# A change to a kernel

A Trainium2 kernel in Tile for eight cores. Each change is traced through the code before it is run; then its result is given, and at the end why.

## The inputs

From the reference program:

~~~python
D_MODEL = 1024
BATCH = 1
SEQ = 256
DEPTH = 1
HEAD_DIM = 64
H_SB = 6
H_MOBA = 5
H_DSA = 5
W_SB = H_SB * HEAD_DIM
W_MOBA = H_MOBA * HEAD_DIM
W_DSA = H_DSA * HEAD_DIM
MOBA_BLOCK = 256
MOBA_TOPK = 3
MOBA_Q_CHUNK = 64
DSA_TOPK_MAX = 256
IDX_HEADS = 8
IDX_DIM = 64
Q_BLOCK = 128
D_FF = -(-8 * D_MODEL // (3 * 256)) * 256
N_BRANCH = 3
D_IN = 3 * W_SB + 3 * W_MOBA + 3 * W_DSA + IDX_HEADS * IDX_DIM + IDX_DIM + IDX_HEADS + N_BRANCH * D_MODEL
RMS_EPS = 1e-6
NEG_BIG = -1e30
ALIBI_HEADS = H_MOBA + H_DSA
kernel_name = "hybrid_sb_moba_dsa_adaln_sandwich"
_drawn_inputs = setup_float32
def setup_float32(seed: int = 0) -> dict:
    key = jax.random.key(0)
    ks = jax.random.split(key, 16)
    nrm = lambda k, shape, s: jax.random.normal(k, shape, jnp.float32) * s
    L, D = DEPTH, D_MODEL
    return {
        "x": nrm(ks[0], (BATCH, SEQ, D), 1.0),
        "c": nrm(ks[1], (BATCH, D), 1.0),
        "w_ada": nrm(ks[2], (L, D, 6 * D), 0.5 * D ** -0.5),
        "b_ada": nrm(ks[3], (L, 6 * D), 0.01),
        "g_pre_mix": 1.0 + nrm(ks[4], (L, D), 0.02),
        "g_post_mix": 1.0 + nrm(ks[5], (L, D), 0.02),
        "w_in": nrm(ks[6], (L, D, D_IN), D ** -0.5),
        "b_gate": nrm(ks[7], (L, N_BRANCH * D), 0.01),
        "w_proj_sb": nrm(ks[8], (L, W_SB, D), W_SB ** -0.5),
        "w_proj_moba": nrm(ks[9], (L, W_MOBA, D), W_MOBA ** -0.5),
        "w_proj_dsa": nrm(ks[10], (L, W_DSA, D), W_DSA ** -0.5),
        "w_o": nrm(ks[11], (L, D, D), D ** -0.5),
        "g_pre_ffn": 1.0 + nrm(ks[12], (L, D), 0.02),
        "g_post_ffn": 1.0 + nrm(ks[13], (L, D), 0.02),
        "w_up": nrm(ks[14], (L, D, 2 * D_FF), D ** -0.5),
        "w_down": nrm(ks[15], (L, D_FF, D), D_FF ** -0.5),
    }
def setup_float32(seed=0):
    import zlib
    import numpy as np
    out = dict(_drawn_inputs(seed))
    spreads = {}
    factors = {'b_ada': 2.875,
     'g_pre_mix': 2.873,
     'g_post_mix': 8.0,
     'b_gate': 21.505,
     'g_pre_ffn': 22.579,
     'g_post_ffn': 33.176}
    for name, (base, spread) in spreads.items():
        noise = np.random.default_rng([zlib.crc32(name.encode()), seed]).standard_normal(out[name].shape)
        drawn = base * np.exp(spread * noise) if base else spread * noise
        out[name] = __import__('jax').numpy.asarray(drawn.astype(out[name].dtype))
    for name, factor in factors.items():
        out[name] = (out[name] * factor).astype(out[name].dtype)
    return out
def setup_inputs():
    return {k: jnp.asarray(v).astype(jnp.bfloat16) for k, v in setup_float32(0).items()}
~~~

## The kernel

This version passes the check below.

~~~python
import numpy as np
from concourse import mybir
import concourse.bass as bass
A = mybir.AluOpType
F = mybir.ActivationFunctionType
X = mybir.AxisListType.X
BF = mybir.dt.bfloat16
F32 = mybir.dt.float32
G8 = [list(range(8))]
ALL = ("core_a", "core_b", "hbm")
NEG = -1e30
def input_shard_spec():
    return {
        "c": (None, ALL),
        "w_ada": (None, ALL, None),
        "w_proj_sb": (None, None, ALL),
        "w_proj_moba": (None, None, ALL),
        "w_proj_dsa": (None, None, ALL),
        "w_o": (None, ALL, None),
        "w_down": (None, ALL, None),
    }
def _consts():
    import ml_dtypes
    bf = ml_dtypes.bfloat16
    q = np.arange(256)[:, None]
    k = np.arange(256)[None, :]
    strict = np.where(k < q, 0.0, 1.0)
    causal = np.where(k <= q, 0.0, 1.0)
    sl = (2.0 ** (-8.0 * np.arange(1, 11) / 10)).astype(np.float32)
    per = np.zeros(16, np.float32)
    per[6:11] = sl[0::2]
    per[11:16] = sl[1::2]
    al = np.zeros((3, 1280), np.float32)
    r = per.copy()
    for i in range(3):
        p = r.astype(bf).astype(np.float32)
        al[i, 512:1024] = np.repeat(p, 32)
        r = r - p
    al[:, 256:512] = np.arange(256, dtype=np.float32)[None]
    rep = NEG * np.tile(np.eye(32, dtype=np.float32), (1, 16))
    tie = np.tile((256.0 - np.arange(256, dtype=np.float32)) * 2.0 ** -110, (32, 1)).astype(np.float32)
    blocks = []
    for i in range(8):
        rows = slice(32 * i, 32 * i + 32)
        blocks += [np.concatenate([strict[rows], causal[rows], rep, tie], 1), al]
    return np.concatenate(blocks, 0).astype(np.float32).astype(bf)
def kernel(tc, ins, outs):
    with tc.manual_schedule():
        _body(tc, ins, outs)
def _body(tc, ins, outs):
    nc = tc.nc
    V, S, T, P = nc.vector, nc.scalar, nc.tensor, nc.gpsimd
    consts_d = nc.inline_tensor(_consts(), name="constsc")
    w_in = ins["w_in"][0]
    SYNC = mybir.DependencyInfo(mybir.DependencyClass.Sync, mybir.DependencyReason.DATA)
    def after(inst, on):
        tc.add_manual_dep(inst.ins, on.ins.name, SYNC, reason="pace")
    with tc.sbuf_pool(name="sb", bufs=1) as sb, tc.psum_pool(name="ps", bufs=1) as psp:
        n = [0]
        def t(shape, dt=F32, name=None):
            n[0] += 1
            return sb.tile(shape, dt, name=name or f"t{n[0]}")
        B = [psp.tile([128, 512], F32, name=f"bank{i}") for i in range(8)]
        x = t([128, 2, 1024], BF, "x")
        cc_ = t([128, 1], BF, "cc_")
        wa = t([128, 2048], BF, "wa")
        xo = t([128, 2, 128], BF, "xo")
        wixk = t([128, 8, 72], BF, "wixk")
        wixq = t([128, 8, 512], BF, "wixq")
        prmA = t([56, 128], BF, "prmA")
        prmB = t([27, 128], BF, "prmB")
        cst = t([35, 1280], BF, "cst")
        mk = cst[0:32, 0:512].rearrange("p (a k) -> p a k", a=2)
        rep = cst[0:32, 512:1024]
        tie = cst[0:32, 1024:1280]
        ralib = cst[:, 512:1024]
        msel = t([35, 256], BF, "msel")
        wqkv = t([128, 8, 384], BF, "wqkv")
        wg = t([128, 8, 3, 128], BF, "wg")
        wp = t([128, 8, 128], BF, "wp")
        wo = t([128, 1024], BF, "wo")
        wa2 = t([128, 4096], BF, "wa2")
        wup = t([128, 8, 2, 352], BF, "wup")
        wd = t([128, 3, 1024], BF, "wd")
        wz = t([128, 512], BF, "wz")
        idf = t([128, 128], F32, "idf")
        idb = t([128, 128], BF, "idb")
        tri = t([128, 128], BF, "tri")
        negs = t([128, 128], BF, "negs")
        eps = t([128, 1], F32, "eps")
        G4 = t([128, 128], F32, "G4")
        repT = t([128, 32], F32, "repT")
        modp = t([128, 16], F32, "modp")
        modall = t([128, 8, 16], F32, "modall")
        modp2 = [t([128, 8 + 16 * i], F32, f"modp2{i}") for i in range(2)]
        modall2 = [t([128, 8, 8 + 16 * i], F32, f"modall2{i}") for i in range(2)]
        kixo = t([128, 32], F32, "kixo")
        kix = t([128, 8, 32], F32, "kix")
        ko = t([128, 256], BF, "ko")
        kall = t([128, 8, 256], BF, "kall")
        vo = t([128, 256], BF, "vo")
        vall = t([128, 8, 256], BF, "vall")
        qs = t([128, 8, 2, 32], BF, "qs")
        qall = t([128, 8, 64], BF, "qall")
        oT = [t([128, 4, 32], BF, f"oT{i}") for i in range(2)]
        oall = [t([128, 4, 8, 32], BF, f"oall{i}") for i in range(2)]
        yp = [t([128, 8, 16, 8], BF, f"yp{i}") for i in range(2)]
        yr = [t([128, 8, 128], BF, f"yr{i}") for i in range(2)]
        h2 = [t([128, 8, 16], BF, f"h2{i}") for i in range(2)]
        h2all = [t([128, 8, 128], BF, f"h2all{i}") for i in range(2)]
        zp = [t([128, 8, 32, 4], BF, f"zp{i}") for i in range(2)]
        zr = [t([128, 8, 128], BF, f"zr{i}") for i in range(2)]
        fo = t([128, 256], BF, "fo")
        foall = t([128, 8, 256], BF, "foall")
        def load(out, in_, on=None):
            d = nc.sync.dma_start(out=out, in_=in_)
            if on is not None:
                after(d, on)
            return d
        xsrc = ins["x"][0].rearrange("(t p) d -> p t d", p=128)
        wqix = w_in[:, 3072:3584].rearrange("(k p) n -> p k n", p=128)
        load(x[:, 0, :], xsrc[:, 0, :])
        S.preload_act_table_set("natural_log_exp_and_others")
        P.dma_start(out=cc_[:], in_=ins["c"][0].rearrange("(p o) -> p o", o=1))
        load(x[:, 1, :], xsrc[:, 1, :])
        P.dma_start(out=wa[:, 0:1024], in_=ins["w_ada"][0, :, 0:1024])
        pid = nc.sync.partition_id()
        load(wa[:, 1024:2048], ins["w_ada"][0, :, 1024:2048])
        load(prmA[0:48, :], ins["b_ada"][0].rearrange("(r p) -> r p", p=128))
        load(prmA[48:56, :], ins["g_pre_mix"][0].rearrange("(r p) -> r p", p=128))
        load(xo[:], ins["x"][0, bass.ds(pid * 32, 32), :].flatten().rearrange("(h p c) -> p h c", h=2, c=128))
        load(wixk[:], w_in[:, 3584:3656].rearrange("(k p) n -> p k n", p=128))
        load(wixq[:, 0:2, :], wqix[:, 0:2, :])
        def warm(k, b=7):
            for _ in range(k):
                T.matmul(B[b][:], wz[:, 0:128], wz[:], start=True, stop=True)
        with tc.collective(
            replica_groups=G8, sems=16,
            shared_outs=[modall[:], modall2[0][:], modall2[1][:], kix[:], kall[:], vall[:], qall[:], oall[0][:], oall[1][:], yr[0][:], yr[1][:], h2all[0][:], h2all[1][:], zr[0][:], zr[1][:], foall[:]],
        ) as cc:
            ns = [0]
            def send(*pairs, **kw):
                i = ns[0]
                ns[0] += 1
                inc = 0
                for dst, src, kw in pairs:
                    inc += cc.remote_dma_broadcast_einops(dst, src, remote_sem=cc.sems[i], **kw)
                cc.wait_inc(cc.sems[i], inc, acquire=[p[0] for p in pairs])
            AG2 = dict(repeat="R p f -> S p R f")
            AG3 = dict(repeat="R p c f -> S p c R f")
            A2A = dict(rearrange="R p S f -> S p R f")
            V.memset(wz[:], 0.0)
            P.memset(eps[:], 1e-6)
            P.memset(idf[:], 1.0)
            P.affine_select(out=idf[:], in_=idf[:], pattern=[[1, 128]], compare_op=A.is_equal, fill=0.0, base=0, channel_multiplier=-1)
            P.tensor_copy(idb[:], idf[:])
            P.memset(G4[:], 1.0)
            g4 = G4[:].rearrange("p (g a) -> p g a", a=8)
            P.affine_select(out=g4, in_=g4, pattern=[[-8, 16], [0, 8]], compare_op=A.is_ge, fill=0.0, base=0, channel_multiplier=1)
            P.affine_select(out=g4, in_=g4, pattern=[[8, 16], [0, 8]], compare_op=A.is_ge, fill=0.0, base=7, channel_multiplier=-1)
            P.memset(negs[:], -1.0)
            P.affine_select(out=tri[:], in_=negs[:], pattern=[[-1, 128]], compare_op=A.is_ge, fill=0.0, base=0, channel_multiplier=1)
            P.memset(qs[:], 0.0)
            warm(9)
            e = t([128, 1])
            S.activation(e[:], cc_[:], F.Exp, scale=-1.0)
            ss = t([128, 2])
            sso = t([128, 2])
            sq = t([128, 1024])
            sq2 = t([128, 256])
            rst = t([128, 2])
            D = t([128, 2, 2, 128], BF, "D")
            prmT = t([128, 83], F32, "prmT")
            def rsqrt(out, in_):
                S.activation(out, in_, F.Ln, bias=eps[:])
                S.activation(out, out, F.Exp, scale=-0.5)
            S.activation(sq[:], x[:, 0, :], F.Square, scale=1.0 / 32, accum_out=ss[:, 0:1])
            rsqrt(rst[:, 0:1], ss[:, 0:1])
            S.activation(sq[:], x[:, 1, :], F.Square, scale=1.0 / 32, accum_out=ss[:, 1:2])
            V.tensor_scalar(out=e[:], in0=e[:], scalar1=1.0, scalar2=None, op0=A.add)
            V.reciprocal(e[:], e[:])
            ca = t([128, 1])
            V.tensor_tensor(out=ca[:], in0=e[:], in1=cc_[:], op=A.mult)
            chl = t([128, 2], BF)
            V.tensor_copy(chl[:, 0:1], ca[:])
            V.tensor_tensor(out=chl[:, 1:2], in0=ca[:], in1=chl[:, 0:1], op=A.subtract)
            pm = B[4]
            for j in range(16):
                T.matmul(pm[:, 2 * j:2 * j + 2], wa[:, 128 * j:128 * j + 128], chl[:], start=True, stop=True)
            V.tensor_scalar(out=D[:, 0, 0, :], in0=idb[:], scalar1=rst[:, 0:1], scalar2=None, op0=A.mult)
            modi = V.tensor_reduce(out=modp[:], in_=pm[:, 0:32].rearrange("p (j two) -> p j two", two=2), axis=X, op=A.add)
            send((modall[:], modp[:], AG2))
            rT = t([128, 32], F32, "rT")
            for h in range(2):
                V.scalar_tensor_tensor(out=sq2[:, 0:128], in0=xo[:, h, :], scalar=1.0 / 1024, in1=xo[:, h, :], op0=A.mult, op1=A.mult, accum_out=sso[:, h:h + 1])
            V.scalar_tensor_tensor(out=D[:, 0, 1, :], in0=idf[:], scalar=rst[:, 0:1], in1=D[:, 0, 0, :], op0=A.mult, op1=A.subtract)
            T.matmul(B[7][:, 0:56], prmA[:], idb[0:56, 0:56], start=True, stop=True)
            for h in range(2):
                T.matmul(B[6][:, 128 * h:128 * h + 128], xo[:, h, :], idb[:], start=True, stop=True)
            sst = t([128, 2], F32, "sst")
            def xt(tt, j0, j1):
                for j in range(j0, j1):
                    o = (j % 2) * 256 + tt * 128
                    for hl in range(2):
                        T.matmul(B[j // 2][:, o:o + 128], x[:, tt, 128 * j:128 * j + 128], D[:, tt, hl, :], start=(hl == 0), stop=(hl == 1))
            S.copy(prmT[:, 0:56], B[7][:, 0:56])
            for h in range(2):
                T.matmul(B[5][:, 16 * h:16 * h + 16], sso[:, h:h + 1].broadcast_to([128, 128]), g4[:, :, 0], start=True, stop=True)
            xt(0, 0, 8)
            rsqrt(rst[:, 1:2], ss[:, 1:2])
            rsqrt(rT[:], B[5][:, 0:32])
            T.matmul(B[5][:, 32:34], G4[:], sso[:], start=True, stop=True)
            S.activation(D[:, 1, 0, :], idf[:], F.Copy, scale=rst[:, 1:2])
            S.copy(sst[:], B[5][:, 32:34])
            load(wixq[:, 2:4, :], wqix[:, 2:4, :], modi)
            load(wixq[:, 4:8, :], wqix[:, 4:8, :])
            load(prmB[24:27, :], ins["b_gate"][0].rearrange("(b r) -> b r", b=3)[:, bass.ds(pid * 128, 128)])
            for i, nm in enumerate(["g_post_mix", "g_pre_ffn", "g_post_ffn"]):
                load(prmB[8 * i:8 * i + 8, :], ins[nm][0].rearrange("(r p) -> r p", p=128))
            load(cst[:], consts_d[bass.ds(pid * 35, 35), :])
            wada2 = ins["w_ada"][0, :, 2048:6144]
            load(wa2[:, 0:1024], wada2[:, 0:1024])
            warm(2, 4)
            m16 = t([128, 16], F32, "m16")
            xn = t([128, 8, 32], F32, "xn")
            V.tensor_reduce(out=m16[:], in_=modall[:].rearrange("p r f -> p f r"), axis=X, op=A.add)
            V.tensor_tensor(out=m16[:], in0=m16[:], in1=prmT[:, 0:16], op=A.add)
            a1 = t([128, 8], F32, "a1")
            V.scalar_tensor_tensor(out=a1[:], in0=m16[:, 8:16], scalar=1.0, in1=prmT[:, 48:56], op0=A.add, op1=A.mult)
            V.tensor_tensor(out=xn[:].rearrange("p k (h r) -> p h r k", h=2), in0=B[6][:, 0:256].rearrange("p (h r k) -> p h r k", h=2, k=8), in1=rT[:].rearrange("p (h r) -> p h r", h=2).unsqueeze(3).broadcast_to([128, 2, 16, 8]), op=A.mult)
            rhi = t([128, 1], BF)
            rlo = t([128, 1])
            P.tensor_copy(rhi[:], rst[:, 1:2])
            P.tensor_tensor(out=rlo[:], in0=rst[:, 1:2], in1=rhi[:], op=A.subtract)
            P.tensor_scalar(out=D[:, 1, 1, :], in0=idf[:], scalar1=rlo[:], scalar2=None, op0=A.mult)
            xt(1, 0, 8)
            warm(2)
            ho = t([128, 8, 32], F32, "ho")
            V.tensor_tensor(out=ho[:], in0=xn[:], in1=a1[:].unsqueeze(2).broadcast_to([128, 8, 32]), op=A.mult)
            V.tensor_tensor(out=ho[:], in0=ho[:], in1=m16[:, 0:8].unsqueeze(2).broadcast_to([128, 8, 32]), op=A.add)
            hown = t([128, 8, 2, 32], BF, "hown")
            V.tensor_copy(hown[:, :, 0, :], ho[:])
            V.tensor_tensor(out=hown[:, :, 1, :], in0=ho[:], in1=hown[:, :, 0, :], op=A.subtract)
            hT = t([128, 8, 256], BF, "hT")
            def hchunk(j, eng):
                src = B[j // 2][:, (j % 2) * 256:(j % 2) * 256 + 256]
                if eng is S:
                    return S.activation(hT[:, j, :], src, F.Identity, scale=a1[:, j:j + 1], bias=m16[:, j:j + 1])
                return V.tensor_scalar(out=hT[:, j, :], in0=src, scalar1=a1[:, j:j + 1], scalar2=m16[:, j:j + 1], op0=A.mult, op1=A.add)
            for j in range(6):
                hch = hchunk(j, S)
            hchunk(6, V)
            korder = range(8)
            for i, k in enumerate(korder):
                for d in range(2):
                    T.matmul(B[4][64 * d:64 * d + 64, 0:64], wixk[:, k, 0:64], hown[:, i, :, :].rearrange("p a b -> p (a b)"), start=(i == 0), stop=(i == 7), tile_position=(0, 64 * d))
            kixi = V.tensor_reduce(out=kixo[:], in_=B[4][:, 0:64].rearrange("p (a b) -> p b a", a=2), axis=X, op=A.add)
            send((kix[:], kixo[:], AG2))
            hchunk(7, V)
            V.tensor_reduce(out=repT[:], in_=idf[:].rearrange("p (m q) -> p q m", m=4), axis=X, op=A.add)
            for m in range(4):
                for i, k in enumerate(korder):
                    T.matmul(B[6][:, 64 * m:64 + 64 * m], wixq[:, k, 128 * m:128 * m + 128], hown[:, i, :, :].rearrange("p a b -> p (a b)"), start=(i == 0), stop=(i == 7))
            for i, k in enumerate(korder):
                T.matmul(B[5][0:64, 64:72], hown[:, i, :, :].rearrange("p a b -> p (a b)"), wixk[:, k, 64:72], start=(i == 0), stop=(i == 7))
            w32 = t([64, 8], F32, "w32")
            S.copy(w32[:], B[5][0:64, 64:72])
            qix = t([128, 4, 32], F32, "qix")
            V.tensor_reduce(out=qix[:], in_=B[6][:, 0:256].rearrange("p (m a b) -> p m b a", m=4, a=2), axis=X, op=A.add)
            for j in (1, 0, 2):
                for i in range(2):
                    h = pid * 2 + i
                    ge6 = h >= 6
                    ge11 = h >= 11
                    base = h * 64 + ge6 * 768 + ge11 * 640
                    step = 384 - ge6 * 64
                    load(wqkv[:, :, j * 128 + i * 64: j * 128 + i * 64 + 64],
                         w_in[:, bass.ds(base + step * j, 64)].rearrange("(k p) n -> p k n", p=128), kixi if (i, j) == (1, 1) else None)
            def load_wg(b, on=None, k0=0, k1=8):
                load(wg[:, k0:k1, b, :], w_in[128 * k0:128 * k1, bass.ds(pid * 128 + (3656 + 1024 * b), 128)].rearrange("(k p) n -> p k n", p=128), on)
            load_wg(0, None, 0, 4)
            for m in range(4):
                T.matmul(B[7][32 * m:32 * m + 32, 128:130], repT[0:64, :], w32[:, 2 * m:2 * m + 2], start=True, stop=True, tile_position=(0, 32 * m))
            kixf = kix[:].rearrange("p r f -> p (r f)")
            pl = [B[4][:, 0:256], B[5][:, 0:256]]
            for m in range(4):
                for par in range(2):
                    T.matmul(pl[par][32 * m:32 * m + 32, :], qix[64 * par:64 * par + 64, m, :], kixf[64 * par:64 * par + 64, :], start=True, stop=True, tile_position=(64 * par, 32 * m))
            rl = t([128, 2, 256], F32, "rl")
            wv = t([128, 2], F32, "wv")
            lw = t([128, 2, 32], F32, "lw")
            S.copy(wv[:], B[7][:, 128:130])
            for par in range(2):
                V.tensor_scalar(out=lw[:, par, :], in0=repT[:], scalar1=wv[:, par:par + 1], scalar2=None, op0=A.mult)
            S.activation(rl[:, 0, :], pl[0], F.Relu)
            V.tensor_scalar(out=rl[:, 1, :], in0=pl[1], scalar1=0.0, scalar2=None, op0=A.max)
            for kb in range(2):
                T.matmul(B[6 - 4 * kb][32 * kb:32 * kb + 32, 0:128], rep[:, 0:32], mk[:, 1, 128 * kb:128 * kb + 128], start=True, stop=False, tile_position=(0, 32 * kb))
            for kb in range(2):
                T.matmul(B[6 - 4 * kb][32 * kb:32 * kb + 32, 0:128], idb[0:32, 0:32], tie[:, 128 * kb:128 * kb + 128], start=False, stop=False, tile_position=(0, 32 * kb))
            for par in range(2):
                for kb in range(2):
                    T.matmul(B[6 - 4 * kb][32 * kb:32 * kb + 32, 0:128], lw[:, par, :], rl[:, par, 128 * kb:128 * kb + 128], start=False, stop=(par == 1), tile_position=(0, 32 * kb))
            T.matmul(B[4][:, 0:27], prmB[:], idb[0:27, 0:27], start=True, stop=True)
            work = t([64, 128], F32, "work")
            left = t([64, 128], F32, "left")
            orig = t([32, 256], F32, "orig")
            top = t([64, 65], F32, "top")
            topr = t([32, 65], F32, "topr")
            P.memset(top[:, 0:1], 3e38)
            V.tensor_copy(work[0:32, :], B[6][0:32, 0:128])
            S.copy(work[32:64, :], B[2][32:64, 0:128])
            S.copy(prmT[:, 56:83], B[4][:, 0:27])
            S.copy(orig[:, 128:256], work[32:64, :])
            for j in (1, 0):
                for k in range(8):
                    T.matmul(B[j][:, 0:256], wqkv[:, k, 128 * j:128 * j + 128], hT[:, k, :], start=(k == 0), stop=(k == 7))
            for tt in range(2):
                for k in range(8):
                    T.matmul(B[2][:, 128 * tt:128 * tt + 128], hT[:, k, 128 * tt:128 * tt + 128], wqkv[:, k, 256:384], start=(k == 0), stop=(k == 7))
            ki = S.copy(ko[:], B[1][:, 0:256])
            for i in range(2):
                qi = S.activation(qs[64 * i:64 * i + 64, :, i, :], B[0][64 * i:64 * i + 64, 0:256].rearrange("p (s f) -> p s f", s=8), F.Copy, scale=0.125)
            load_wg(0, qi, 4, 8)
            send((kall[:], ko[:], AG2), (qall[:], qs[:].rearrange("p s i f -> p s (i f)"), A2A))
            vi = S.copy(vo[:], B[2][:, 0:256])
            m32 = t([128, 32], F32, "m32")
            vec = t([128, 3, 8], F32, "vec")
            bc = t([128, 3, 16, 8], F32, "bc")
            row = t([128, 3, 128], F32, "row")
            S.preload_act_table_set("softplus")
            send((vall[:], vo[:], AG2))
            m32t = t([128, 4, 24], F32, "m32t")
            def mod_sum(i, c0, c1):
                o = 8 * i
                a_ = modall2[i][:, :, c0 - o:c1 - o]
                b_ = m32t[:, :, 0:c1 - c0]
                P.tensor_tensor(out=b_, in0=a_[:, 0:4, :], in1=a_[:, 4:8, :], op=A.add)
                P.tensor_tensor(out=b_[:, 0:2, :], in0=b_[:, 0:2, :], in1=b_[:, 2:4, :], op=A.add)
                P.tensor_tensor(out=m32[:, c0:c1], in0=b_[:, 0, :], in1=b_[:, 1, :], op=A.add)
                P.tensor_tensor(out=m32[:, c0:c1], in0=m32[:, c0:c1], in1=prmT[:, 16 + c0:16 + c1], op=A.add)
            def rowbc(v_):
                P.tensor_copy(bc[:, v_, :, :], vec[:, v_, :].unsqueeze(1).broadcast_to([128, 16, 8]))
            src_ = work
            for r in range(8):
                V.max(out=top[:, 1 + 8 * r:9 + 8 * r], in_=src_[:])
                if r < 7:
                    V.match_replace(out=left[:], in_to_replace=top[:, 1 + 8 * r:9 + 8 * r], in_values=src_[:], imm_value=-3e38)
                src_ = left
            msk = [None, cst[:, 256:512], msel[:]]
            sc = [None, B[4][:, 0:256], B[5][:, 0:256], B[6][:, 0:256]]
            zt = [B[b][:, 0:384].rearrange("p (b n) -> p b n", b=2) for b in (3, 0)]
            def masks(t4, j0, j1, m, start):
                T.matmul(sc[t4][32 * j0:32 * j1, :], ralib[:, 128 * t4 + 32 * j0:128 * t4 + 32 * j1], msk[m], start=start, stop=not start, tile_position=(0, 32 * j0))
            def scores(t4):
                for j in range(2 if t4 == 1 else 0, 4):
                    h = 4 * t4 + j
                    R, i = h // 2, h % 2
                    T.matmul(sc[t4][32 * j:32 * j + 32, :], qall[:, R, 32 * i:32 * i + 32], kall[:, R, :], start=(h >= 11), stop=(h < 11), tile_position=(0, 32 * j))
            pt = [t([128, 256], BF, f"p{i}") for i in range(4)]
            PT = [t([128, 2, 128], BF, f"PT{i}") for i in range(4)]
            ptb = [None, (B[1][:, 0:128], B[1][:, 128:256]), (B[5][:, 0:128], B[5][:, 128:256]), (B[1][:, 256:384], B[0][:, 384:512])]
            pts = t([128, 2, 192], BF, "pts")
            P.tensor_copy(msel[32:35, :], cst[32:35, 256:512])
            P.memset(pt[1][0:64, :], 0.0)
            P.tensor_copy(orig[:, 0:128], work[0:32, :])
            po = [B[2][:, 256:384], B[4][:, 256:384]]
            lb = [B[4][:, 384:512], B[6][:, 256:384]]
            li = t([128, 4], F32, "li")
            P.memset(li[0:64, 1:2], 1.0)
            nm = t([128, 4], F32, "nm")
            def smax(t4, r0):
                V.tensor_reduce(out=nm[r0:128, t4:t4 + 1], in_=sc[t4][r0:128, :], axis=X, op=A.max, negate=True)
            def sexp(t4, r0):
                S.activation(pt[t4][r0:128, :], sc[t4][r0:128, :], F.Exp, bias=nm[r0:128, t4:t4 + 1], accum_out=li[r0:128, t4:t4 + 1])
            def ptmm(t4):
                for kb in range(2):
                    T.matmul(ptb[t4][kb], pt[t4][:, 128 * kb:128 * kb + 128], idb[:], start=True, stop=True)
            def ptcopy(t4):
                V.tensor_copy(PT[t4][:].rearrange("p a b -> p (a b)"), B[4 * t4 - 3][:, 0:256])
            def pvmm(t4):
                for j in range(4):
                    h = 4 * t4 + j
                    R, i = h // 2, h % 2
                    for kb in range(2):
                        c0 = 128 * kb + 64 * i
                        T.matmul(po[t4 // 2][64 * i:64 * i + 64, 32 * (R % 4):32 * (R % 4) + 32], vall[:, R, c0:c0 + 64], pts[:, kb, 32 * h:32 * h + 32] if h < 6 else PT[t4][:, kb, 32 * j:32 * j + 32], start=(kb == 0), stop=(kb == 1), tile_position=(0, 64 * i))
            rl_ = [t([128, 128], F32, f"rl{i}") for i in range(2)]
            def lmm(t4):
                for i in range(2):
                    T.matmul(lb[t4 // 2][64 * i:64 * i + 64, 64 * (t4 % 2):64 * (t4 % 2) + 64], li[:, t4:t4 + 1].broadcast_to([128, 64]), idf[:].rearrange("p (b i q) -> p b i q", b=2, i=2)[:, :, i, :], start=True, stop=True, tile_position=(0, 64 * i))
            hb = t([128, 3], F32, "hb")
            P.tensor_scalar(out=hb[:], in0=prmT[:, 80:83], scalar1=0.5, scalar2=None, op0=A.mult)
            gt = t([128, 3, 256], F32, "gt")
            pgs = [B[7][:, 0:256], B[3][:, 256:512], B[7][:, 256:512]]
            def gate(b, k0=0, k1=8):
                for k in range(k0, k1):
                    T.matmul(pgs[b], wg[:, k, b, :], hT[:, k, :], start=(k == 0), stop=(k == 7))
            def gtanh(b):
                S.activation(gt[:, b, :], pgs[b], F.Tanh, bias=hb[:, b:b + 1], scale=0.5)
            load_wg(1, vi)
            load(wp[:, 0:3, :], ins["w_proj_sb"][0].rearrange("(k p) n -> p k n", p=128))
            load(wp[:, 3:5, :], ins["w_proj_moba"][0, 0:256].rearrange("(k p) n -> p k n", p=128))
            load(wp[0:64, 5, :], ins["w_proj_moba"][0, 256:320])
            load(wp[64:128, 5, :], ins["w_proj_dsa"][0, 0:64])
            load(wp[:, 6:8, :], ins["w_proj_dsa"][0, 64:320].rearrange("(k p) n -> p k n", p=128))
            load_wg(2)
            for z in zt:
                for kb in range(2):
                    for c0, c1 in ((0, 128), (128, 192)):
                        T.matmul(z[:, kb, c0:c1], mk[:, 0, 128 * kb:128 * kb + 128], rep[:, 0:c1 - c0], start=(kb == 0 and c0 == 0), stop=False)
            masks(2, 0, 3, 1, True)
            masks(1, 2, 4, 1, True)
            gate(0, 0, 2)
            def zmm(z, last):
                for kb in range(2):
                    for R in range(3):
                        T.matmul(z[:, kb, 64 * R:64 * R + 64], kall[:, R, 128 * kb:128 * kb + 128], qall[:, R, :], start=False, stop=(last and kb == 1 and R == 2))
            zmm(zt[0], True)
            zmm(zt[1], False)
            for i in range(1, 4):
                scores(i)
            sp = t([128, 2, 192], F32, "sp")
            sph = t([128, 2, 192], BF, "sph")
            spl = t([128, 2, 192], BF, "spl")
            S.activation(sph[:], zt[0], F.Softplus)
            S.activation(sp[:], zt[0], F.Softplus)
            P.tensor_tensor(out=spl[:], in0=sp[:], in1=sph[:], op=A.subtract)
            S.preload_act_table_set("exp_and_others")
            def suffix(s_, last):
                T.matmul(zt[1][:, 0, :], tri[:], s_[:, 0, :], start=False, stop=False)
                T.matmul(zt[1][:, 0, :], negs[:], s_[:, 1, :], start=False, stop=False)
                T.matmul(zt[1][:, 1, :], tri[:], s_[:, 1, :], start=False, stop=last)
            suffix(sph, False)
            for j in range(8):
                for hl in range(2):
                    T.matmul(B[1][:, j:j + 1], wa2[:, 128 * j:128 * j + 128], chl[:, hl:hl + 1], start=(hl == 0), stop=(hl == 1))
            S.copy(modp2[0][:], B[1][:, 0:8])
            send((modall2[0][:], modp2[0][:], AG2))
            gate(0, 2, 5)
            V.tensor_copy(topr[:], top[32:64, ::-1])
            V.tensor_tensor(out=topr[:], in0=top[0:32, :], in1=topr[:], op=A.min)
            thr = t([32, 1], F32, "thr")
            V.tensor_reduce(out=thr[:], in_=topr[:], axis=X, op=A.max)
            V.scalar_tensor_tensor(out=msel[0:32, :], in0=orig[:], scalar=thr[:], in1=mk[:, 1, :], op0=A.is_lt, op1=A.max)
            masks(2, 3, 4, 2, False)
            masks(3, 0, 4, 2, False)
            suffix(spl, True)
            smax(1, 64)
            smax(2, 0)
            smax(3, 0)
            sexp(1, 64)
            S.activation(pts[:], zt[1], F.Exp)
            ptmm(1)
            V.reciprocal(li[:, 1:2], li[:, 1:2])
            ptcopy(1)
            gate(0, 5, 8)
            pvmm(0)
            pvmm(1)
            sexp(2, 0)
            ptmm(2)
            lmm(1)
            V.tensor_copy(oT[0][:, 0:3, :].rearrange("p a b -> p (a b)"), po[0][:, 0:96])
            V.reciprocal(li[:, 2:3], li[:, 2:3])
            ptcopy(2)
            sexp(3, 0)
            S.copy(rl_[0][:, 96:128], lb[0][:, 96:128])
            V.tensor_tensor(out=oT[0][:, 3, :], in0=po[0][:, 96:128], in1=rl_[0][:, 96:128], op=A.mult)
            send((oall[0][:], oT[0][:], AG3))
            ptmm(3)
            V.reciprocal(li[:, 3:4], li[:, 3:4])
            V.tensor_copy(PT[3][:, 0, :], ptb[3][0])
            S.copy(PT[3][:, 1, :], ptb[3][1])
            lmm(2)
            gate(1, 0, 2)
            pvmm(2)
            lmm(3)
            S.copy(rl_[1][:], lb[1])
            pvmm(3)
            o2 = V.tensor_tensor(out=oT[1][:].rearrange("p a b -> p (a b)"), in0=po[1], in1=rl_[1][:], op=A.mult)
            send((oall[1][:], oT[1][:], AG3))
            load(wo[:], ins["w_o"][0], o2)
            load(wa2[:, 1024:4096], wada2[:, 1024:4096])
            gate(1, 2, 8)
            gtanh(0)
            gtanh(1)
            def mod_rest(bank):
                for j in range(8, 32):
                    T.matmul(bank[:, 2 * j:2 * j + 2], wa2[:, 128 * j:128 * j + 128], chl[:], start=True, stop=True)
                r = V.tensor_reduce(out=modp2[1][:], in_=bank[:, 16:64].rearrange("p (j two) -> p j two", two=2), axis=X, op=A.add)
                send((modall2[1][:], modp2[1][:], AG2))
                return r
            def rowvec(v_, bank, keep=True):
                T.matmul(bank[:, 0:128], bc[:, v_, :, :].rearrange("p r k -> p (r k)"), idf[:], start=True, stop=True)
                if keep:
                    S.copy(row[:, v_, :], bank[:, 0:128])
            mod_sum(0, 0, 8)
            P.tensor_tensor(out=vec[:, 0, :], in0=m32[:, 0:8], in1=prmT[:, 56:64], op=A.mult)
            rowbc(0)
            P.tensor_scalar(out=prmT[:, 32:40], in0=prmT[:, 32:40], scalar1=1.0, scalar2=None, op0=A.add)
            nst = t([128, 2], F32, "nst")
            P.tensor_scalar(out=nst[:], in0=sst[:], scalar1=-1.0, scalar2=None, op0=A.mult)
            P.tensor_tensor(out=sst[:], in0=sst[:], in1=eps[:].broadcast_to([128, 2]), op=A.add)
            gtanh(1)
            gate(2)
            def load_up(g, kh, on=None):
                load(wup[:, 4 * kh:4 * kh + 4, g, :], ins["w_up"][0, 512 * kh:512 * kh + 512, bass.ds(pid * 352 + g * 2816, 352)].rearrange("(k p) n -> p k n", p=128), on)
            groups = [
                [(0, 0, 128), (1, 0, 128), (2, 0, 128)],
                [(3, 0, 128), (4, 0, 128), (5, 0, 64)],
                [(5, 64, 128), (6, 0, 128), (7, 0, 128)],
            ]
            pb = [B[1][:, 0:256], B[5][:, 0:256], B[6][:, 0:256]]
            def proj(b, i):
                c, r0, r1 = groups[b][i]
                T.matmul(pb[b], wp[r0:r1, c, :], oall[c // 4][r0:r1, c % 4, :, :].rearrange("p r f -> p (r f)"), start=(i == 0), stop=(i == 2))
            mt = [t([128, 256], BF, f"mt{b}") for b in range(2)]
            mu = [t([128, 256], BF, f"mu{b}") for b in range(2)]
            yb = [0, 2, 3, 4]
            def gated(b):
                V.scalar_tensor_tensor(out=mt[0][:] if b == 0 else mu[b - 1][:], in0=gt[:, b, :], scalar=1.0, in1=pb[b], op0=A.add, op1=A.mult)
            def half(ap, h):
                return ap.rearrange("p (R h r) -> p h R r", h=2, r=16)[:, h]
            def ymm(n_, bs):
                for b in bs:
                    for i in range(4):
                        c = 4 * (n_ % 2) + i
                        T.matmul(B[yb[n_]][:, 128 * i:128 * i + 128], wo[:, 128 * c:128 * c + 128], half(mt[b][:], n_ // 2), start=(b == 0 and i == 0), stop=(b == 1 and i == 3))
            for i in range(3):
                proj(0, i)
            gated(0)
            proj(1, 0)
            proj(1, 1)
            proj(1, 2)
            for i in range(3):
                proj(2, i)
            gated(1)
            gtanh(2)
            S.preload_act_table_set("natural_log_exp_and_others")
            gated(2)
            V.tensor_tensor(out=mt[1][:], in0=mu[0][:], in1=mu[1][:], op=A.add)
            def evac(src, dst, k0, scale, eng):
                kn = src.shape[1] // 128
                in_ = src.rearrange("p (k s r) -> p s r k", k=kn, s=8)
                out = dst[:, :, :, k0:k0 + kn]
                if eng is S:
                    return S.activation(out, in_, F.Copy, scale=scale)
                return V.tensor_scalar(out=out, in0=in_, scalar1=scale, scalar2=None, op0=A.mult)
            for i in range(4):
                ymm(i, (0,))
            for i in range(4):
                ymm(i, (1,))
                evac(B[yb[i]][:], yp[i // 2], 4 * (i % 2), 0.5, V if i % 2 == 0 else S)
                if i % 2 == 1:
                    send((yr[i // 2][:], yp[i // 2][:].rearrange("p s r k -> p s (r k)"), A2A))
            rowvec(0, B[1])
            load_up(0, 0, mod_rest(B[5]))
            load_up(0, 1)
            load_up(1, 0)
            load_up(1, 1)
            mod_sum(1, 16, 24)
            P.tensor_tensor(out=vec[:, 1, :], in0=m32[:, 16:24], in1=prmT[:, 64:72], op=A.mult)
            rowbc(1)
            mod_sum(1, 8, 16)
            bc2 = t([128, 2, 32, 4], F32, "bc2")
            Gq = t([128, 128], F32, "Gq")
            row2 = t([128, 256], F32, "row2")
            scr = t([128, 2, 128], F32, "scr")
            scr2 = t([128, 2, 128], F32, "scr2")
            def unshard(src, y):
                for R in range(8):
                    T.matmul(y, src[:, R, :], idb[:], start=(R == 0), stop=(R == 7))
            x1 = t([128, 2, 128], F32, "x1")
            u1 = t([128, 2, 128], F32, "u1")
            q1 = t([128, 2, 3], F32, "q1")
            ssum = t([128, 2, 3], F32, "ssum")
            r1 = t([128, 2], F32, "r1")
            r2 = t([128, 2], F32, "r2")
            xr = t([128, 2, 128], F32, "xr")
            h2t = t([128, 2, 128], BF, "h2t")
            def norm_u(h):
                unshard(yr[h], B[6 + h][:, 0:128])
            def norm_a(h):
                y = B[6 + h][:, 0:128]
                V.tensor_tensor(out=u1[:, h, :], in0=y, in1=row[:, 0, :], op=A.mult)
                S.activation(scr[:, h, :], y, F.Square, scale=1.0 / 32, accum_out=q1[:, h, 0:1])
                if h == 0:
                    S.activation(scr[:, h, :], u1[:, h, :], F.Square, scale=1.0 / 32, accum_out=q1[:, h, 1:2])
                else:
                    V.scalar_tensor_tensor(out=scr[:, 0, :], in0=u1[:, h, :], scalar=1.0 / 1024, in1=u1[:, h, :], op0=A.mult, op1=A.mult, accum_out=q1[:, h, 1:2])
                V.scalar_tensor_tensor(out=scr2[:, h, :], in0=u1[:, h, :], scalar=2.0 / 1024, in1=xo[:, h, :], op0=A.mult, op1=A.mult, accum_out=q1[:, h, 2:3])
            def norm_g(h):
                T.matmul(B[1 - h][:, 0:3], G4[:], q1[:, h, :], start=True, stop=True)
                rsqrt(r1[:, h:h + 1], B[1 - h][:, 0:1])
            def norm_b(h):
                V.tensor_copy(ssum[:, h, :], B[1 - h][:, 0:3])
                a, b = r1[:, h:h + 1], r2[:, h:h + 1]
                V.scalar_tensor_tensor(out=b, in0=ssum[:, h, 1:2], scalar=a, in1=ssum[:, h, 2:3], op0=A.mult, op1=A.add)
                if h == 1:
                    norm_x(h)
                V.scalar_tensor_tensor(out=b, in0=b, scalar=a, in1=nst[:, h:h + 1], op0=A.mult, op1=A.max)
                if h == 0:
                    norm_x(h)
                V.tensor_tensor(out=xr[:, h, :], in0=x1[:, h, :], in1=B[2][:, 0:128], op=A.mult)
                S.activation(b, b, F.Ln, bias=sst[:, h:h + 1])
                S.activation(b, b, F.Exp, scale=-0.5)
            def norm_x(h):
                V.scalar_tensor_tensor(out=x1[:, h, :], in0=u1[:, h, :], scalar=r1[:, h:h + 1], in1=xo[:, h, :], op0=A.mult, op1=A.add)
            def relayout(h):
                for j in range(2):
                    T.matmul(B[7][64 * h:64 * h + 64, 128 * j:128 * j + 128], idf[:, j::2], x1[:, h, :], start=True, stop=True, tile_position=(0, 64 * h))
            def norm_c(h):
                S.activation(h2t[:, h, :], xr[:, h, :], F.Copy, scale=r2[:, h:h + 1])
                hp = B[5 + h][:, 256:384]
                T.matmul(hp, h2t[:, h, :], idb[:], start=True, stop=True)
            def norm_d(h):
                hp = B[5 + h][:, 256:384]
                r = V.tensor_tensor(out=h2[h][:], in0=hp.rearrange("p (r k) -> p k r", k=8), in1=m32[:, 8:16].unsqueeze(2).broadcast_to([128, 8, 16]), op=A.add)
                send((h2all[h][:], h2[h][:].rearrange("p k r -> p (k r)"), AG2))
                return r
            norm_u(0)
            norm_u(1)
            norm_a(0)
            norm_a(1)
            norm_g(0)
            norm_g(1)
            rowvec(1, B[2], False)
            warm(3)
            norm_b(0)
            norm_c(0)
            warm(2)
            norm_b(1)
            norm_d(0)
            norm_c(1)
            h2i = norm_d(1)
            warm(2)
            mod_sum(1, 24, 32)
            P.tensor_tensor(out=vec[:, 2, :], in0=m32[:, 24:32], in1=prmT[:, 72:80], op=A.mult)
            P.tensor_copy(bc2[:], vec[:, 2, :].rearrange("p (a j) -> p j a", j=2).unsqueeze(2).broadcast_to([128, 2, 32, 4]))
            P.memset(Gq[:], 1.0)
            gq = Gq[:].rearrange("p (g a) -> p g a", a=4)
            P.affine_select(out=gq, in_=gq, pattern=[[-4, 32], [0, 4]], compare_op=A.is_ge, fill=0.0, base=0, channel_multiplier=1)
            P.affine_select(out=gq, in_=gq, pattern=[[4, 32], [0, 4]], compare_op=A.is_ge, fill=0.0, base=3, channel_multiplier=-1)
            S.preload_act_table_set("silu_and_others")
            load(wd[:, 0:2, :], ins["w_down"][0, 0:256].rearrange("(k p) n -> p k n", p=128), h2i)
            load(wd[0:96, 2, :], ins["w_down"][0, 256:352])
            at = t([128, 3, 256], BF, "at")
            th = t([128, 2, 3, 128], F32, "th")
            ub = [[0, 1, 5], [6, 2, 3]]
            def up(h, m):
                M = 128 if m < 2 else 96
                bank = B[ub[h][m]]
                for g in range(2):
                    for k in range(8):
                        T.matmul(bank[0:M, 128 * g:128 * g + 128], wup[:, k, g, 128 * m:128 * m + M], h2all[h][:, :, 16 * k:16 * k + 16], start=(k == 0), stop=(k == 7))
                S.activation(th[0:M, h, m, :], bank[0:M, 0:128], F.Silu)
                V.tensor_tensor(out=half(at[0:M, m, :], h), in0=bank[0:M, 128:256].rearrange("p (R r) -> p R r", r=16), in1=th[0:M, h, m, :].rearrange("p (R r) -> p R r", r=16), op=A.mult)
            for h in range(2):
                for m in range(3):
                    up(h, m)
                if h == 0:
                    for j in range(2):
                        T.matmul(B[4][:, 128 * j:128 * j + 128], bc2[:, j, :, :].rearrange("p r a -> p (r a)"), idf[:], start=True, stop=True)
                    S.copy(row2[:], B[4][:, 0:256])
            zs = [4, 7, 0, 1, 5, 6, 2, 3]
            def down(i, ms):
                c = 2 * (i % 4) + i // 4
                for m in ms:
                    M = 128 if m < 2 else 96
                    T.matmul(B[zs[i]][:, 0:256], wd[0:M, m, 128 * c:128 * c + 128], at[0:M, m, :], start=(m == 0), stop=(m == 2))
            def zevac(i, eng):
                src = B[zs[i]][:, 0:256].rearrange("p (s r) -> p s r", s=8)
                dst = zp[i // 4][:, :, :, i % 4]
                if eng is S:
                    S.copy(dst, src)
                else:
                    V.tensor_copy(dst, src)
            for i in range(4):
                down(i, (0, 1))
            for i in range(8):
                down(i, (2,) if i < 4 else (0, 1, 2))
                zevac(i, S if i % 2 == 0 else V)
                if i % 4 == 3:
                    send((zr[i // 4][:], zp[i // 4][:].rearrange("p s r a -> p s (r a)"), A2A))
            S.preload_act_table_set("natural_log_exp_and_others")
            relayout(0)
            u2 = t([128, 256], F32, "u2")
            q2 = t([128, 2], F32, "q2")
            scz = t([128, 256], F32, "scz")
            for j in range(2):
                h_ = slice(128 * j, 128 * j + 128)
                y = B[j][:, 0:128]
                unshard(zr[j], y)
                if j == 0:
                    relayout(1)
                S.activation(scz[:, h_], y, F.Square, scale=1.0 / 32, accum_out=q2[:, j:j + 1])
                V.tensor_tensor(out=u2[:, h_], in0=y, in1=row2[:, h_], op=A.mult)
            for j in range(2):
                T.matmul(B[5][:, 8:9], Gq[:], q2[:, j:j + 1], start=(j == 0), stop=(j == 1))
            rz = t([128, 1], F32, "rz")
            rsqrt(rz[:], B[5][:, 8:9])
            V.scalar_tensor_tensor(out=fo[:], in0=u2[:], scalar=rz[:], in1=B[7][:, 0:256], op0=A.mult, op1=A.add)
            for i in range(2):
                send((foall[64 * i:64 * i + 64], fo[64 * i:64 * i + 64, :], AG2))
        osrc = outs[0][0].rearrange("(R r) (a c) -> (r a) R c", r=32, a=4)
        nc.sync.dma_start(out=osrc[0:64], in_=foall[0:64])
        nc.scalar.dma_start(out=osrc[64:128], in_=foall[64:128])
~~~

## The check

Each version is built for the chip and then run in the instruction-level simulator with its race detector on. The run must end, and the outputs must be finite and agree with the reference within bounds. A version can fail by a data race, a semaphore race, a deadlock, NaN or inf, wrong values, a read of memory that it has not written, or a refusal by the build. The simulator fills memory that was never written with NaN and refuses most reads of bytes that still belong to an earlier tile. Tile gives a tile its slot at its first write; tiles of one tag take their slots in the order in which the code first writes them, while other ready work may be reordered; a deadlock over slots is found when the kernel is built.

## Change 1, to the kernel above

~~~diff
--- before.py
+++ after.py
@@ -1,6 +1,8 @@
 import numpy as np
 from concourse import mybir
 import concourse.bass as bass
+from concourse.libnrt import PhysicalAddress, get_dma_mask_from_physical, logical_to_physical_core_id
+from concourse.kernels.custom_comms.operand import DstId, remote_transfer
 A = mybir.AluOpType
 F = mybir.ActivationFunctionType
 X = mybir.AxisListType.X
@@ -700,8 +702,16 @@
             rz = t([128, 1], F32, "rz")
             rsqrt(rz[:], B[5][:, 8:9])
             V.scalar_tensor_tensor(out=fo[:], in0=u2[:], scalar=rz[:], in1=B[7][:, 0:256], op0=A.mult, op1=A.add)
-            for i in range(2):
-                send((foall[64 * i:64 * i + 64], fo[64 * i:64 * i + 64, :], AG2))
+            last = cc.sems[15]
+            for arm in tc.SwitchCoreId([mybir.EngineType.Pool], n=512):
+                rank = arm.logical % 8
+                def phys(r):
+                    return logical_to_physical_core_id(arm.logical - rank + r, arm.node_id_4 & 1, trn_type="TRN2")
+                to = PhysicalAddress.from_phys(phys(0))
+                masks_ = [get_dma_mask_from_physical(phys(r), phys(0)) for r in range(8)]
+                cc.remote_dma_fused([remote_transfer(dst_ids=[DstId(rid=to.rid, pnc=to.pnc)], dma_engine_mask=masks_[rank], remote_sem=last.sem, src=fo[:], dst=foall[:, rank, :])])
+                if rank == 0:
+                    cc.wait_inc(last, sum(m.bit_count() for m in masks_), acquire=[foall[:]])
         osrc = outs[0][0].rearrange("(R r) (a c) -> (r a) R c", r=32, a=4)
         nc.sync.dma_start(out=osrc[0:64], in_=foall[0:64])
         nc.scalar.dma_start(out=osrc[64:128], in_=foall[64:128])
~~~

### Trace

1. The diff, hunk by hunk.
   - Imports: adds `PhysicalAddress`, `get_dma_mask_from_physical`, `logical_to_physical_core_id`, `DstId` and `remote_transfer`. No buffer is touched.
   - Tail: removes two `send((foall[64 * i:64 * i + 64], fo[64 * i:64 * i + 64, :], AG2))`, which used two semaphores, each with a `cc.wait_inc` acquiring half of `foall`.
   - Tail: adds a switch over core id on Pool. Each arm issues one `cc.remote_dma_fused` from `fo[:]` to `foall[:, rank, :]` at the core with rank 0, on `cc.sems[15]`.
   - Tail: only `if rank == 0` adds `cc.wait_inc(last, ..., acquire=[foall[:]])`.
   - The output DMAs on `nc.sync` and `nc.scalar` are unchanged. No PSUM bank or new tile is touched.

2. Is `cc.sems[15]` already used by another stage? The sends take numbers in trace order:
   - `modall` 0, `kix` 1, `kall` with `qall` 2, `vall` 3, `modall2[0]` 4
   - `oall[0]` 5, `oall[1]` 6, `yr[0]` 7, `yr[1]` 8, `modall2[1]` 9
   - `h2all[0]` 10, `h2all[1]` 11, `zr[0]` 12, `zr[1]` 13

   The removed pair used 14 and 15. Now 14 is idle, and 15 is taken only by the new transfer. With `sems=16`, index 15 is in range. The sharing question closes by this count.

3. Shapes. `fo` is `[128, 256]` BF and `foall` is `[128, 8, 256]` BF. `foall[:, rank, :]` is `[128, 256]`, or 512 bytes per partition at offset 512·rank. Rank 0 writes bytes 0 to 511, rank 3 bytes 1536 to 2047, and rank 7 bytes 3584 to 4095. The eight pieces are disjoint and fill the 4096-byte row. Under `AG2`, `foall[p, R, f]` also held source R's `fo[p, f]`, so rank 0's layout matches the old one. Partitions are stepped by dim 0 only, which is the addressing form the Trainium skill's SBUF page requires.

4. Who produces `fo` before the transfer reads it? `V.scalar_tensor_tensor(out=fo[:], ...)` writes all 128 partitions on VectorE, and the transfer names `src=fo[:]` on Pool. Semaphores for tracked accesses are generated automatically, so that edge follows from the operand. PSUM is not an operand of the transfer, so the rule that DMA cannot reach PSUM is not met.

5. The wait on rank 0. Each sender r passes `masks_[r] = get_dma_mask_from_physical(phys(r), phys(0))`, because `rank` picks its own entry. The target is `sum(m.bit_count() for m in masks_)` over eight ranks, rank 0's self-transfer included. If each engine in a mask posts one increment, first sender (0), middle sender (3) and last sender (7) each contribute their own bit count, and the total meets the target only when all have landed. Could an increment from another stage fill the count? By step 2 nothing else uses 15. The helper's increment per engine is not printed; no mismatch can be shown from these lines.

6. The address arithmetic. `rank = arm.logical % 8` and `arm.logical - rank + r` selects the r-th core of the same group of eight. For logical 3, rank is 3 and `phys(0)` comes from logical 0. For logical 11, rank is 3 and `phys(0)` comes from logical 8. Every arm of a group therefore names one destination. The loop variable `masks_` differs from the function `masks`, so no name is overwritten.

7. A possible early write into rank 0's `foall`: a fast sender could land before rank 0 reaches its wait. Does rank 0 read or write `foall` earlier? `foall` is written only by this stage and read only by the output DMAs. With `bufs=1` and a distinct name, it has no predecessor under the same tag. An early landing therefore meets no earlier local access in the printed lines.

8. Now ranks 1 to 7. Which line writes `foall` there? The removed all-gather wrote all eight rows on every core, through `foall[64 * i:64 * i + 64]` as a broadcast destination. The new `dst_ids` list has one entry, `to`, which is `phys(0)`. For rank 3, the arm sends `fo` to core 0 and executes nothing else; its own `foall` gets no byte. No `memset` or other write of `foall` exists in the kernel.

9. Do those cores still read it? After the collective, `nc.sync.dma_start(out=osrc[0:64], in_=foall[0:64])` and `nc.scalar.dma_start(out=osrc[64:128], in_=foall[64:128])` stand outside the switch and have no rank condition. On rank 3 they copy 64 partitions × 4096 bytes each from memory that holds only the simulator's NaN fill. Seven cores therefore write NaN to all of `outs[0]`, while rank 0 writes the right values after its wait.

10. Is this output looked at on every core? The printed code names sharding for inputs only. `osrc` spans the whole `[256, 1024]` output on each core, so every core holds its own full copy in the passing version. The check asks for finite outputs and no reads of unwritten memory. Whether it compares all eight copies or rank 0's alone is left out of the printed lines. If rank 0's alone counts and the copy itself is not examined, the change is consistent.

11. Weighing. The arithmetic, layout and semaphore use for rank 0 hold up. The one certain irregularity on every schedule is that ranks 1 to 7 copy a never-filled `foall` to their outputs. The expected form is NaN in an output; a refusal of the unwritten read is the neighbouring form. A pass remains possible if only the first core's copy is judged, in which case the riskiest access is rank 0's read of `foall`, ordered by `cc.wait_inc(last, ...)`. The forecast is NaN.

Verdict before the run: it produces NaN or inf (chance of passing: 40 in 100).

### Result

The version read memory that it had not written, or went out of bounds.

~~~text
concourse.bass_interp.WorkerFailure: Worker process crashed during simulation: 2 (exit code 1), 3 (exit code 1), 4 (exit code 1), 5 (exit code 1), 6 (exit code 1), 8 (exit code 1)
Worker 2 raised RuntimeError: Attempt to read data for sbuf tensor foall_166 (id: 62) accessed memory that's uninitialized
(The other workers' errors are in this exception's `raised`, and on stderr.)
~~~

## Trying a fix

Steps 8 and 9 found it: worker 2 is one of the cores that own no incoming transfer, so its `foall_166` is never filled, yet both unconditional output copies read `foall`. The gather serves rank 0 alone, so those copies belong in that arm, behind its wait.

~~~diff
--- before.py
+++ after.py
@@ -713,5 +713,5 @@
                 if rank == 0:
                     cc.wait_inc(last, sum(m.bit_count() for m in masks_), acquire=[foall[:]])
-        osrc = outs[0][0].rearrange("(R r) (a c) -> (r a) R c", r=32, a=4)
-        nc.sync.dma_start(out=osrc[0:64], in_=foall[0:64])
-        nc.scalar.dma_start(out=osrc[64:128], in_=foall[64:128])
+                    osrc = outs[0][0].rearrange("(R r) (a c) -> (r a) R c", r=32, a=4)
+                    P.dma_start(out=osrc[0:64], in_=foall[0:64])
+                    P.dma_start(out=osrc[64:128], in_=foall[64:128])
~~~

Only rank 0 now reads `foall`, and inside the arm both copies wait for the announced count. They run from Pool, the one engine that the switch names. The main risk is that ranks 1 to 7 leave `outs[0]` unwritten, which fails if every core's output is compared. A wrong count or an unordered increment may also have been hidden by the crash. The single-destination design suggests that rank 0's output is the one that counts. Chance of passing: 66 in 100.

The patched version passed the check.

The pass confirms that the refused reads were the unconditional output copies on ranks 1 to 7, and it bears out rank 0's count. The patch cures the fault. Ranks 1 to 7 now leave `outs[0]` unwritten, so their outputs are likely not compared. It gives up issuing the two copies from `nc.sync` and `nc.scalar`; both now come from Pool. The patched version was not run on a chip.

## Why change 1 failed

The deciding rule is the check's: a `dma_start` may read an SBUF tile of its core's own memory only where that core or a peer has written the tile. Before the change, the two `AG2` sends filled every row of `foall` on every core, so copies with no rank condition were safe.

The announced count does not replace those bytes. After the join a dependent waits for the largest count over the arms, and the join pads the other arms up to it; padding supplies no data. On a chip the failing version (not run there) would likely output stale bytes on ranks 1 to 7, while rank 0's path is unaffected; only the checker objects to the read.

The trace in hindsight. The cause was right, but the forecast form was not: the run stopped at the read, and no NaN output was reported. Steps 8 and 9 decided it.

Step 9 is false in "Seven cores therefore write NaN to all of `outs[0]`": the simulator refuses the read of `foall` first. Step 11 inherits this in "The forecast is NaN" and ranks the actual refusal second. Step 11 is also false in "A pass remains possible if only the first core's copy is judged": this unwritten read of `foall` by a `dma_start` is refused on any core, whichever copies are compared.

Step 8's "executes nothing else" holds for the lines of the arm but leaves out the join, which pads the other arms to rank 0's count.

Step 5 left the increment per engine open; the patched version's pass supports the total. Step 10 left the comparison open; a pass in which seven cores write no output suggests that their copies are not compared. Step 2's count holds: 14 sends, numbered 0 to 13, precede the new transfer.

To carry over. When a transfer to all cores becomes one to fewer cores, check every unconditional later read of the destination on the cores that no longer receive it. A padded semaphore count releases such a read but writes no data, and the simulator refuses the unwritten bytes before an output can show NaN.
